# A change to a kernel

A Trainium2 kernel in raw Bass. Each change is traced through the code before it is run; then its result is given, and at the end why.

## The inputs

From the reference program:

~~~python
D_MODEL = 1024
BATCH = 1
SEQ = 1024
DEPTH = 2
N_MIX = 2
N_RWKV = (DEPTH + 1) // 2
N_ATTN = DEPTH // 2
N_VRES = max(N_RWKV - 1, 0)
RWKV_HEAD = 64
RWKV_HEADS = D_MODEL // RWKV_HEAD
DECAY_LORA = 64
ICLR_LORA = 64
VRES_LORA = 32
GATE_LORA = 128
GN_EPS = 64e-5
HEAD_DIM = 64
N_Q_HEADS = D_MODEL // HEAD_DIM
N_KV_HEADS = 4
GROUP = N_Q_HEADS // N_KV_HEADS
QKV_DIM = (N_Q_HEADS + 2 * N_KV_HEADS) * HEAD_DIM
WINDOW = 128
BLOCK = 128
ROPE_THETA = 500000.0
ROPE_DIM = HEAD_DIM // 4
D_FF = ((8 * D_MODEL // 3 + 255) // 256) * 256
RMS_EPS = 1e-6
kernel_name = "hybrid_rwkv7_swa_sink_swiglu_sandwich"
_drawn_inputs = setup_inputs
def setup_inputs(seed: int = 0) -> dict:
    key = jax.random.key(seed)
    ks = iter(jax.random.split(key, 40))
    D, H, N = D_MODEL, RWKV_HEADS, RWKV_HEAD
    nrm = lambda shape, scale: scale * jax.random.normal(next(ks), shape, jnp.float32)
    return {
        "x": nrm((BATCH, SEQ, D), 1.0),
        "norm_g": 1.0 + nrm((DEPTH, 4, D), 0.05),
        "rwkv_x_mix": jax.random.uniform(next(ks), (N_RWKV, 6, D), jnp.float32),
        "rwkv_w_rkv": nrm((N_RWKV, 3, D, D), D ** -0.5),
        "rwkv_w0": jax.random.uniform(next(ks), (N_RWKV, D), jnp.float32, -6.5, -1.5),
        "rwkv_w1": nrm((N_RWKV, D, DECAY_LORA), D ** -0.5),
        "rwkv_w2": nrm((N_RWKV, DECAY_LORA, D), 0.1 * DECAY_LORA ** -0.5),
        "rwkv_a0": nrm((N_RWKV, D), 0.1),
        "rwkv_a1": nrm((N_RWKV, D, ICLR_LORA), D ** -0.5),
        "rwkv_a2": nrm((N_RWKV, ICLR_LORA, D), 0.5 * ICLR_LORA ** -0.5),
        "rwkv_v0": 1.0 + nrm((N_VRES, D), 0.1),
        "rwkv_v1": nrm((N_VRES, D, VRES_LORA), D ** -0.5),
        "rwkv_v2": nrm((N_VRES, VRES_LORA, D), 0.5 * VRES_LORA ** -0.5),
        "rwkv_g1": nrm((N_RWKV, D, GATE_LORA), D ** -0.5),
        "rwkv_g2": nrm((N_RWKV, GATE_LORA, D), GATE_LORA ** -0.5),
        "rwkv_k_k": 0.85 + nrm((N_RWKV, D), 0.05),
        "rwkv_k_a": 1.0 + nrm((N_RWKV, D), 0.05),
        "rwkv_r_k": -0.04 + nrm((N_RWKV, H, N), 0.05),
        "rwkv_lnx_w": 1.0 + nrm((N_RWKV, D), 0.05),
        "rwkv_lnx_b": nrm((N_RWKV, D), 0.02),
        "rwkv_w_o": nrm((N_RWKV, D, D), D ** -0.5),
        "attn_w_qkv": nrm((N_ATTN, D, QKV_DIM), D ** -0.5),
        "attn_b_qkv": nrm((N_ATTN, QKV_DIM), 0.02),
        "attn_sinks": nrm((N_ATTN, N_Q_HEADS), 1.0),
        "attn_w_o": nrm((N_ATTN, N_Q_HEADS * HEAD_DIM, D), (N_Q_HEADS * HEAD_DIM) ** -0.5),
        "attn_b_o": nrm((N_ATTN, D), 0.02),
        "ffn_w_gate_up": nrm((DEPTH, D, 2 * D_FF), D ** -0.5),
        "ffn_w_down": nrm((DEPTH, D_FF, D), D_FF ** -0.5),
    }
def setup_inputs(seed=0):
    import zlib
    import numpy as np
    out = dict(_drawn_inputs(seed))
    spreads = {}
    factors = {'rwkv_w1': 8.0, 'rwkv_w2': 8.0, 'attn_sinks': 6.84}
    for name, (base, spread) in spreads.items():
        noise = np.random.default_rng([zlib.crc32(name.encode()), seed]).standard_normal(out[name].shape)
        drawn = base * np.exp(spread * noise) if base else spread * noise
        out[name] = __import__('jax').numpy.asarray(drawn.astype(out[name].dtype))
    for name, factor in factors.items():
        out[name] = (out[name] * factor).astype(out[name].dtype)
    return out
~~~

## The kernel

This version passes the check below. Parts that the changes do not touch are left out, as marked.

~~~python
from contextlib import ExitStack
import numpy as np
import concourse.bass as bass
from concourse import mybir
F32 = mybir.dt.float32
F32R = mybir.dt.float32r
ALU = mybir.AluOpType
ACT = mybir.ActivationFunctionType
AX_X = mybir.AxisListType.X
LN_EXP = "natural_log_exp_and_others"
P = 128
D = 1024
T = 1024
KT = D // P
HALF = 512
D_FF = 2816
FG = D_FF // (2 * P)
HD = 64
C = 64
NHP = D // P
# ... lines 21 to 26 left out
LN_SHIFT = 17
N_RKV, N_LORA, N_WO = 0, 24, 27
N_F0 = N_WO + 8
N_QKV = N_F0 + 6 * FG
# ... lines 31 to 36 stand in the diff
def shape_constants():
    i = np.arange(P)
    same = lambda n: (i[:, None] // n) == (i[None, :] // n)
    up = i[None, :] > i[:, None]
# ... lines 41 to 53 left out
    for h in (0, HD):
        for d in range(rope // 2):
            lo, hi = h + d, h + d + rope // 2
# ... lines 57 to 65 left out
    m0 = np.where(band & (kj >= P), 0, far).astype(np.float32)
    at = np.concatenate([cos, sin, perm, m0, m], 1).astype(np.float32)
    return base, rw, at
def build_program(nc, xT, wt, par, lora2, cbase, crw, cat, out):
    ctx = ExitStack()
    with ctx:
        def keep(stack, name, shape, dt=F32):
            return stack.enter_context(nc.sbuf_tensor(name, shape, dt))
        def sem(name):
            return ctx.enter_context(nc.semaphore(name))
        xh = keep(ctx, "xh", [P, KT, T], F32R)
        xl = keep(ctx, "xl", [P, KT, T], F32R)
# ... lines 78 to 80 left out
        sqb = keep(ctx, "sqb", [P, 2, T])
        tmp = keep(ctx, "tmp", [P, 2, T])
        cb = keep(ctx, "cb", [P, 3 * P])
        pr = keep(ctx, "pr", [P, NPAR])
        ident, ones, blk = (cb[:, i * P:(i + 1) * P] for i in range(3))
        rstd = keep(ctx, "rstd", [P, T])
        ps = ctx.enter_context(nc.psum_tensor("ps", [P, 4, T], F32))
# ... lines 88 to 94 left out
        lor = keep(s_ab, "lor", [P, 3, T])
        s_a = ExitStack()
        h = keep(s_a, "h", [P, KT, T + 1])
        xx = keep(s_a, "xx", [P, KT, T])
        ost = keep(s_a, "ost", [P, 2, T])
# ... lines 100 to 140 left out
        T0, T1, T2, T3 = (sqb[:, i // 2, (i % 2) * HALF:(i % 2) * HALF + HALF] for i in range(4))
        T4, T5, T6, T7 = (tmp[:, i // 2, (i % 2) * HALF:(i % 2) * HALF + HALF] for i in range(4))
        rkv_d = nc.dram_tensor("rkv_scratch", [3, NHP, P, T], F32).ap()
        x_d = nc.dram_tensor("x_scratch", [P, KT, T], F32).ap()
        c_in, a_in = sem("const_loaded"), sem("phase_const_loaded")
# ... lines 146 to 152 stand in the diff
        h_ready, xx_ready = sem("h_ready"), sem("shift_diff_ready")
        o_full, o_dma = [sem("spill0_full"), sem("spill1_full")], [sem("spill0_written"), sem("spill1_written")]
        lo_ready = sem("lora_ready")
        res_done = sem("residual_done")
        sg_ready, up_mul, hid_hi, hid_ready = (sem(n) for n in ("silu_ready", "hidden_ready", "hidden_hi_ready", "hidden_split"))
        dn_full, dn_evac, y_zero = sem("down_full"), sem("down_added"), sem("y_zeroed")
        st_full = [sem(f"st{i}_full") for i in range(14)]
        st_evac = [sem(f"st{i}_evac") for i in range(14)]
        dt_ready, x1_ready = sem("Dt_ready"), sem("X1_ready")
        e_ready = sem("E_ready")
        rhs_full, rhs_sbr, sa_full, sa_sbr, ds_full, s_ready = (sem(n) for n in (
            "rhs_full", "rhs_copied", "sa_full", "sa_copied", "chunk_done", "state_ready"))
        l_in, lg_in, r_in, k_in = sem("l2_loaded"), sem("l2g_loaded"), sem("r_loaded"), sem("k_loaded")
        v_in = [sem("v_loaded0"), sem("v_loaded1")]
        zw_f, za_f, mean_f, ss_f, var_f, g_f, bon_f = (sem(n + "_full") for n in ("zw", "za", "mean", "ss", "var", "g", "bonus"))
        zw_e, za_e, mean_e, ss_e, var_e, g_e, bon_e = (sem(n + "_read") for n in ("zw", "za", "mean", "ss", "var", "g", "bonus"))
        ksq_r, s_r, sm_r, P_r, ssm_r, rinv_r, prep_done, rk_r, sp_ready = (sem(n) for n in (
            "key_square", "decay_sum", "decay_sum_prev", "decays", "ss_clamped", "key_rnorm", "prep_done", "rk_ready", "state_decayed"))
        y_sb, yc_r, ysq_r, yrs_r, z_r, zhi_r, z_ready = (sem(n) for n in (
            "y_copied", "y_centred", "y_square", "y_rstd", "z_ready", "z_hi", "z_split"))
        pq_r = sem("post_params")
        y_tile, pp_r = sem("y_tile_done"), sem("prep_params")
        raw_r, rot_f, rot_r = sem("qkv_raw"), sem("rotated_full"), sem("rope_done")
        vtr_f, vtr_r, kd_r, pad_r = sem("v_transposed"), sem("v_tokens"), sem("keys_ready"), sem("kv_padded")
        s_f, sm_m, nm_r, p_r, p_n, pt_f, pt_r, o_f, o_r = (sem(n) for n in (
            "scores_full", "scores_masked", "max_ready", "probs_ready", "probs_normed",
            "pT_full", "pT_copied", "o_full", "o_hi"))
        oz_r, den_r = sem("o_split"), sem("denominators_ready")
        st_out = sem("out_written")
        class Own:
            def __init__(self, eng, s):
                self.eng, self.s, self.n, self.r = eng, s, 0, 0
            def link(self, ins):
                self.n += 1
                ins.then_inc(self.s, 1)
                self.eng.wait_ge(self.s, self.r + self.n)
        def bank(b):
            return ps[:, b // 2, (b % 2) * HALF:(b % 2) * HALF + HALF]
        def halves():
            return [(0, HALF), (HALF, T)]
        def inv_bank(s, g):
            return (2 * s + g) % 3
        def prior(s, g):
            e = 2 * s + g
            if e >= 3:
# ... lines 198 to 203 stand in the diff
        def _(sp):
            sp.dma_start(cb[:], cbase).then_inc(c_in, 16)
            sp.dma_start(pr[:], par).then_inc(c_in, 16)
            sp.dma_start(wst[:, 0, :], wt[0]).then_inc(w_dma[0], 16)
            sp.dma_start(wst[:, 1, :], wt[1]).then_inc(w_dma[1], 16)
            with sp.Fori(0, (N_ALL - 3) // 2) as i:
                for u in range(2):
                    sp.wait_ge(w_split, 2 * i + u + 1)
# ... lines 212 to 230 stand in the diff
            def load_piece(hp, pc, first):
                r = 2 * hp + pc
                if not first:
                    pool.wait_ge(prep_done, r)
# ... lines 235 to 243 left out
                pool.dma_start(rin[:], rkv_d[0, hp][:, cols]).then_inc(r_in, 16)
                pool.dma_start(kin[:], rkv_d[1, hp][:, cols]).then_inc(k_in, 16)
                pool.dma_start(vin[:, pc, :], rkv_d[2, hp][:, cols]).then_inc(v_in[pc], 16)
# ... lines 247 to 250 left out
            def merge_masks(k, a, nopr):
                for g in range(2):
# ... lines 253 to 255 left out
                    for lv in range(3):
                        ins = pool.tensor_tensor(Et[g][:, lv], Sm[a][g][:, :, 0, :],
# ... lines 258 to 273 left out
            with pool.Fori(1, NHP - 1) as hp:
                body(hp, False, False)
            body(NHP - 1, False, True)
            pool.wait_ge(z_ready, 16)
# ... lines 278 to 289 stand in the diff
            pool.memset(kd[:, :, 0:P], 0.0)
            pool.memset(vt[:, 0, :, :], 0.0).then_inc(pad_r, 1)
            for it in range(NB * NKV):
                pool.wait_ge(den_r, it + 1)
                for i in range(4):
                    p_i = sc[:, it % 3, i * 2 * P:(i + 1) * 2 * P]
                    ins = pool.tensor_scalar(p_i, p_i, st[:, it % 3, 5, i:i + 1], None, ALU.mult)
# ... lines 297 to 323 stand in the diff
                    for lo, hi in halves():
                        ins = pe.matmul(ps[:, 3, lo:hi], ones, sqb[:, kt % 2, lo:hi],
                                        start=(kt == 0), stop=(kt == KT - 1))
                    ins.then_inc(sq_used, 1)
            stats(0)
            def rkv(j, t, r):
# ... lines 330 to 336 stand in the diff
                with pe.Fori(0, 2) as i:
                    for t in range(4):
                        rkv(j, t, i)
# ... lines 340 to 346 stand in the diff
                b = bank(inv_bank(s, g))
                ps_, pg, back = prior(s, g)
                if not (back and nopr):
                    pe.wait_ge(st_evac[ps_], 2 * (k - back) + pg + 1)
                cols = slice(a * 256 + g * P, a * 256 + g * P + P)
                if s < 2:
                    hh = slice(HD * s, HD * s + HD)
                    for i, L in enumerate((Bt, Kt)):
# ... lines 355 to 453 left out
            def post(e, p, hp, pc, alone):
# ... lines 455 to 467 left out
                else:
# ... lines 469 to 472 left out
                    mm(bank(B_AUX1), l2g[:], lor[:, 2, cols], True).then_inc(g_f, 1)
# ... lines 474 to 510 left out
            pe.wait_ge(lo_ready, 3)
# ... lines 512 to 516 left out
            with pe.Fori(1, NHP - 1) as hp:
# ... lines 518 to 520 left out
                post(e, 15, NHP - 1, 1, 2)
            def project(n0, m0):
                for t in range(8):
# ... lines 524 to 537 stand in the diff
                                                start=(kt == 0 and j == 0), stop=(kt == KT - 1 and j == 2))
                    ins.then_inc(w_used, 1)
                def down(G, n, ws, cc, buf, gated):
                    pe.wait_ge(w_split, n + 1)
                    for m in range(4):
                        if cc == 0 and gated:
                            pe.wait_ge(sg_ready if m % 2 == 0 else up_mul, 2 * (G + 1) + m // 2 + 1)
                        else:
                            pe.wait_ge(dn_evac, 8 * G + 4 * cc + m - 3)
                        for kk in range(2):
                            pe.wait_ge(hid_ready, 2 * G + kk + 1)
# ... lines 549 to 553 left out
                        ins.then_inc(dn_full, 1)
                G = FG * L
                for t in range(4):
                    gate_up(n0 + t, (s0 + t) % 2, t)
                for t in range(4):
                    pe.wait_ge(sg_ready if t % 2 == 0 else up_mul, 2 * G + t // 2 + 1)
# ... lines 560 to 562 left out
                def group(g, n, buf):
                    for t in range(4):
                        pe.wait_ge(dn_evac, 8 * (g - 2) + 4 + t + 1)
                        gate_up(n + t, (s0 + t) % 2, t)
                    down(g - 1, n + 4, s0, 0, 1 - buf, True)
                    down(g - 1, n + 5, 1 - s0, 1, 1 - buf, True)
                with pe.Fori(0, (FG - 3) // 2) as i:
                    for v in range(2):
                        group(2 * i + G + 2 + v, 12 * i + n0 + 10 + 6 * v, v)
                group(G + FG - 1, n0 + 4 + 6 * (FG - 2), 0)
# ... lines 573 to 580 stand in the diff
                n = N_QKV + l
                dense(n, 0, l % 2, None, 7 * KT)
            def turn(l):
                sl = 2 + l % 2
                pe.wait_ge(mm_evac, 8 + l + 1)
# ... lines 586 to 639 left out
                if it >= 1:
                    values(it - 1)
                probs(it)
# ... lines 643 to 652 stand in the diff
            def w_round(n, r, after):
                act.wait_ge(w_dma[n % 2], 8 * r + 16 * (n // 2 + 1))
# ... lines 655 to 702 stand in the diff
                b = bank(inv_bank(s, g))
                act.wait_ge(st_full[s], 2 * k + g + 1)
                if s == 2:
                    if not (type(k) is int and k < 2):
# ... lines 707 to 716 left out
                act.activation(dst, b[:, 0:n], ACT.Copy).then_inc(st_evac[s], 1)
            def scan(f, hp, u, first):
# ... lines 719 to 723 left out
                if ph == 0:
                    act.wait_ge(rhs_full, n + 1)
                    act.activation(rhs_sb[tp, :], b[tp, 0:P], ACT.Copy).then_inc(rhs_sbr, 1)
                elif ph == 1:
# ... lines 728 to 730 left out
                    act.activation(SA[g][tp, :], b[tp, P:2 * P], ACT.Copy).then_inc(sa_sbr, 1)
            def prep(e, r, hp, pc):
                if e == 0:
# ... lines 734 to 739 left out
                    act.activation(T0, bank(B_AUX0), ACT.Sigmoid, bias=pcp[:, 0:1]).then_inc(zw_e, 1)
                    act.wait_ge(za_f, r + 1)
                    act.activation(T5, bank(B_AUX1), ACT.Sigmoid, bias=pcp[:, 1:2]).then_inc(za_e, 1)
                    act.preload_act_table_set(LN_EXP)
                    act.wait_ge(k_in, 16 * (r + 1))
                    act.activation(T6, kin[:], ACT.Square, scale=pcp[:, 2:3]).then_inc(ksq_r, 1)
# ... lines 746 to 751 left out
                else:
                    act.wait_ge(ss_e, r + 1)
                    own.link(act.activation(T6, T6, ACT.Ln, scale=float(2 ** LN_SHIFT)))
                    act.activation(T6, T6, ACT.Exp, scale=-0.5, bias=pr[:, KSH:KSH + 1]).then_inc(rinv_r, 1)
            def post(e, p, hp, pc):
                if e == 0:
                    act.wait_ge(y_tile, 4 * (p + 1))
                    act.activation(ysb[:], bank(B_Y), ACT.Copy).then_inc(y_sb, 1)
                elif e == 1:
                    act.wait_ge(yc_r, p + 1)
                    act.activation(psq, ysb[:], ACT.Square).then_inc(ysq_r, 1)
# ... lines 763 to 766 left out
                else:
                    act.wait_ge(z_r, p + 1)
                    act.activation(xh[:, hp, pc * HALF:(pc + 1) * HALF], zt, ACT.Copy).then_inc(zhi_r, 1)
# ... lines 770 to 802 left out
            n, per = own.n, 4
            with act.Fori(1, NHP - 1) as hp:
                own.r = per * hp - per
                body(hp, False, False)
            assert own.n == n + per
            own.n, own.r = n + per * (NHP - 2), 0
# ... lines 809 to 815 stand in the diff
                    if bias is None:
                        ins = act.activation(y[:, t, :], ps[:, t % 4, :], ACT.Copy)
# ... lines 818 to 828 stand in the diff
                def silu(g, i, count):
                    act.wait_ge(w_used, count)
                    if not (type(g) is int and g == 0):
                        act.wait_ge(up_mul, 2 * g + i - 1)
                    act.activation(sqb[:, i, :], ps[:, 2 * i, :], ACT.Silu).then_inc(sg_ready, 1)
                def hidden(g, i, buf):
                    act.wait_ge(up_mul, 2 * g + i + 1)
                    act.activation(hidh[:, buf, i, :], tmp[:, i, :], ACT.Copy).then_inc(hid_hi, 1)
                G = FG * L
# ... lines 838 to 845 left out
                def group(g, n, r, u, prev, buf):
# ... lines 847 to 855 left out
                    w_round(n + 6, r, (dn_full, 8 * (g - 1) + 4))
                group(G + 1, n0 + 4, 0, used + 4, (w_used, used + 4), 1)
                with act.Fori(0, (FG - 3) // 2) as i:
                    for v in range(2):
                        g = 2 * i + G + 2 + v
                        group(g, n0 + 10 + 6 * v, 12 * i, 8 * i + used + 8 + 4 * v, (dn_full, 8 * (g - 2) + 8), v)
# ... lines 862 to 875 stand in the diff
                act.wait_ge(w_used, U0 + l + 1)
                if l >= 2:
                    act.wait_ge(rot_r, l - 1)
                act.activation(tmp[:, l % 2, :], ps[:, l % 2, :], ACT.Identity,
                               bias=pr[:, BQKV + l:BQKV + l + 1]).then_inc(mm_evac, 1)
            def v_out(l):
                act.wait_ge(rot_f, l + 1)
                kv = 2 * (l - 10)
                act.activation(vt[:, 1:NB + 1, kv:kv + 2, :].rearrange("p n a b -> p n (a b)"),
                               ps[:, 2 + l % 2, :].rearrange("p (n c) -> p n c", c=P), ACT.Copy).then_inc(rot_r, 1)
# ... lines 886 to 895 left out
            def soft(it):
# ... lines 897 to 899 left out
                for i in range(4):
                    ins = act.activation(sc[:, b, i * 2 * P:(i + 1) * 2 * P], sc[:, b, i * 2 * P:(i + 1) * 2 * P], ACT.Exp,
                                         bias=st[:, b, 1, i:i + 1], accum_out=st[:, b, 2, i:i + 1])
                ins.then_inc(p_r, 1)
            def turned(it):
# ... lines 905 to 907 left out
                act.activation(pT[:].rearrange("p a b -> p (a b)"), ps[:, 2, :], ACT.Copy).then_inc(pt_r, 1)
            def o_hi(it):
                n, kv = it // NKV, it % NKV
                act.wait_ge(o_f, it + 1)
                act.activation(xh[:, 2 * kv:2 * kv + 2, n * P:(n + 1) * P],
                               bank(6 + it % 2)[:, 0:2 * P].rearrange("p (a b) -> p a b", b=P), ACT.Copy).then_inc(o_r, 1)
# ... lines 914 to 917 left out
            for it in range(IT):
                if it >= 1:
                    o_hi(it - 1)
                turned(it)
                if it + 2 < IT:
# ... lines 923 to 937 stand in the diff
            stt = dve.scalar_tensor_tensor
# ... lines 939 to 993 stand in the diff
                if s < 2:
                    dve.wait_ge(st_full[s], 2 * k + g + 1)
                    if s == 0 and not (type(k) is int and k < 2):
                        dve.wait_ge(y_tile, 2 * k - 3 + g)
                    dve.tensor_tensor(Sm[a][g][:, s].rearrange("p (i j) c -> p i (j c)", i=2),
                                      b.rearrange("p (i c) -> p i c", i=2),
                                      m_si.unsqueeze(1).to_broadcast([P, 2, 2 * P]), ALU.mult).then_inc(st_evac[s], 1)
                    if s == 1:
                        dve.wait_ge(st_evac[0], 2 * k + g + 1)
                        dve.wait_ge(st_evac[1], 2 * k + g + 1)
                        dve.tensor_tensor(Dt[g][:], Sm[a][g][:, :, 0, :], mu8.unsqueeze(1).to_broadcast([P, 2, P]),
                                          ALU.mult).then_inc(dt_ready, 1)
                        dve.wait_ge(dt_ready, 2 * k + g + 1)
                        dve.tensor_tensor(TT[a][g][:, 0], Dt[g][:], ident.unsqueeze(1).to_broadcast([P, 2, P]),
                                          ALU.add).then_inc(x1_ready, 1)
# ... lines 1009 to 1012 left out
                elif s in (6, 13):
                    dve.wait_ge(st_full[s], 2 * k + g + 1)
                    dve.tensor_tensor(tt0, tt0, b[:, 0:2 * P], ALU.add).then_inc(st_evac[s], 1)
                elif s in (9, 11):
                    dve.wait_ge(st_full[s], 2 * k + g + 1)
                    tt = TT[a][g][:].rearrange("p a b c -> p (a b c)")
                    dve.tensor_tensor(tt, tt, b, ALU.add).then_inc(st_evac[s], 1)
            def scan(f, hp, u, first):
# ... lines 1021 to 1024 left out
                if ph == 0:
# ... lines 1026 to 1033 left out
                    dve.tensor_scalar(SP[:], S[:], pe_col, None, ALU.mult).then_inc(sp_ready, 1)
# ... lines 1035 to 1043 left out
            def prep(e, r, hp, pc, after):
                if e == 0:
                    if pc == 0:
                        src = pr[:, W0:W0 + 40].rearrange("p (v h) -> p v h", h=NHP)[:, :, hp:hp + 1] if type(hp) is int else \
                            pr[:, W0:W0 + 40].rearrange("p (v h) -> p v h", h=NHP)[:, :, bass.ds(hp, 1)]
                        own.link(dve.tensor_copy(pcp[:, 0:5].unsqueeze(2), src))
                        dve.tensor_scalar(pcp[:, 5:6], pcp[:, 3:4], -1.0, 1.0, ALU.mult, ALU.add).then_inc(pp_r, 1)
# ... lines 1051 to 1079 left out
            def post(e, p, hp, pc):
                if e == 0:
                    if pc == 0:
                        src = pr[:, LNW:LNW + 16].rearrange("p (v h) -> p v h", h=NHP)
                        src = src[:, :, hp:hp + 1] if type(hp) is int else src[:, :, bass.ds(hp, 1)]
# ... lines 1085 to 1087 left out
                elif e == 1:
# ... lines 1089 to 1093 left out
                    dve.tensor_tensor(zt, zt, bank(B_AUX1), ALU.mult).then_inc(z_r, 1)
                else:
                    dve.wait_ge(zhi_r, p + 1)
                    cols = slice(pc * HALF, pc * HALF + HALF)
                    dve.tensor_tensor(xl[:, hp, cols], zt, xh[:, hp, cols].bitcast(F32), ALU.subtract).then_inc(z_ready, 1)
# ... lines 1099 to 1125 left out
            dve.wait_ge(lo_ready, 3)
# ... lines 1127 to 1139 left out
            with dve.Fori(1, NHP - 1) as hp:
                own.r = per * hp - per
                body(hp, False, False)
            assert own.n == n + per, own.n - n
            own.n, own.r = n + per * (NHP - 2), 0
            body(NHP - 1, False, True)
            for e in range(3):
# ... lines 1147 to 1155 stand in the diff
                def hidden(g, i):
                    dve.wait_ge(sg_ready, 2 * g + i + 1)
                    dve.wait_ge(w_used, used(g, i))
                    dve.tensor_tensor(tmp[:, i, :], sqb[:, i, :], ps[:, 2 * i + 1, :], ALU.mult).then_inc(up_mul, 1)
                def hidden_lo(g, i, buf):
                    dve.wait_ge(hid_hi, 2 * g + i + 1)
                    dve.tensor_tensor(hidl[:, buf, i, :], tmp[:, i, :], hidh[:, buf, i, :].bitcast(F32),
                                      ALU.subtract).then_inc(hid_ready, 1)
                def used(g, i):
                    return (N_F0 if L == 0 else N_F0 + 4 * FG + 20) + 4 * (g - G) + 2 * i + 2
                def add(g, m):
                    dve.wait_ge(dn_full, 8 * g + m + 1)
                    dve.tensor_tensor(y[:, m, :], y[:, m, :], ps[:, m % 4, :], ALU.add).then_inc(dn_evac, 1)
# ... lines 1169 to 1175 left out
                dve.wait_ge(y_zero, L + 1)
                def group(g, n, buf):
# ... lines 1178 to 1185 left out
                    for m in range(4):
                        add(g - 1, m)
                    w_lo(n + 6, s0)
                    for m in range(4, 8):
                        add(g - 1, m)
                group(G + 1, n0 + 4, 1)
                with dve.Fori(0, (FG - 3) // 2) as i:
                    for v in range(2):
# ... lines 1194 to 1209 stand in the diff
                dve.wait_ge(rot_f, l + 1)
                own.link(dve.tensor_tensor(b, rot, sinT, ALU.mult))
                own.link(dve.tensor_tensor(raw, raw, cosT, ALU.mult))
                if l < 8:
                    own.link(dve.tensor_tensor(raw, raw, b, ALU.add))
                    dve.tensor_scalar(q[:, l, :], raw, SCALE, None, ALU.mult).then_inc(rot_r, 1)
                else:
                    kv = 2 * (l - 8)
                    dve.tensor_tensor(kd[0:HD, kv, P:], raw[0:HD, :], b[0:HD, :], ALU.add).then_inc(kd_r, 1)
                    dve.tensor_tensor(kd[HD:P, kv + 1, P:], raw[HD:P, :], b[HD:P, :], ALU.add).then_inc(rot_r, 1)
# ... lines 1220 to 1225 left out
            def masked(it):
# ... lines 1227 to 1232 left out
                dve.tensor_tensor(s3, ps[:, it % 2, :].rearrange("p (i c) -> p i c", c=2 * P),
                                  msk[min(n, 1)].unsqueeze(1).to_broadcast([P, 4, 2 * P]), ALU.add).then_inc(sm_m, 1)
# ... lines 1235 to 1239 left out
                dve.tensor_tensor(st[:, b, 3, :], st[:, b, 1, :], sk, ALU.add).then_inc(nm_r, 1)
# ... lines 1241 to 1245 left out
            def o_lo(it):
# ... lines 1247 to 1249 left out
                dve.tensor_tensor(xl[:, 2 * kv:2 * kv + 2, dst], bank(6 + it % 2)[:, 0:2 * P].rearrange("p (a b) -> p a b", b=P),
                                  xh[:, 2 * kv:2 * kv + 2, dst].bitcast(F32), ALU.subtract).then_inc(oz_r, 1)
# ... lines 1252 to 1258 left out
                if it + 2 < IT:
                    masked(it + 2)
                if it >= 1:
                    o_lo(it - 1)
# ... lines 1263 to 1273 stand in the diff
        k, n = w.shape
        return w.reshape(k // P, P, n // P, P).transpose(2, 1, 0, 3).reshape(n // P, P, -1)
    def wide(w):
        return np.concatenate([w, np.zeros((w.shape[0], P - w.shape[1]), w.dtype)], 1)
    def ffn(L):
        gu, dn = tiles(f["ffn_w_gate_up"][L]), f["ffn_w_down"][L]
        dn = dn.reshape(FG, 2, P, 2, HALF).transpose(0, 3, 2, 1, 4).reshape(FG, 2, P, T)
# ... lines 1281 to 1306 left out
    xT = f["x"][0].T.reshape(KT, P, T).transpose(1, 0, 2)
# ... lines 1308 to 1321 left out
~~~

## The check

Each version is built for the chip and then run in the instruction-level simulator with its race detector on. The run must end, and the outputs must be finite and agree with the reference within bounds. A version can fail by a data race, a semaphore race, a deadlock, NaN or inf, wrong values, a read of memory that it has not written, or a refusal by the build. The simulator fills memory that was never written with NaN and refuses most reads of bytes that still belong to an earlier tile.

## Change 1, to the kernel above

~~~diff
--- before.py
+++ after.py
@@ -31,6 +31,7 @@
 N_AO = N_QKV + 12
 N_F1 = N_AO + 8
 N_ALL = N_F1 + 6 * FG
+MIX_LAST = (7, 15, 23, 24, 25)
 G0, MIX, W0, A0, KK, KA, RK, LNW, LNB = 0, 64, 112, 120, 128, 136, 144, 152, 160
 BQKV, BO, SINK, EPS_RMS, EPS_GN, KSH = 168, 180, 188, 204, 205, 206
 NPAR = 207
@@ -146,7 +147,11 @@
         w_dma = [sem("w_loaded0"), sem("w_loaded1")]
         w_hi, w_split, w_used = sem("w_hi_ready"), sem("w_split_ready"), sem("w_tile_used")
         mm_evac = sem("tile_evacuated")
+        x_first = [sem(f"x_part{i}_loaded") for i in range(4)]
         x_in, x_out = sem("x_loaded"), sem("x_saved")
+        x_odd, x_used, xx_odd = sem("x_odd_split_ready"), sem("x_tile_used"), sem("shift_diff_odd_ready")
+        acc_sq, acc_done, sum_full = sem("y_square_ready"), sem("y_squares_added"), sem("y_sum_full")
+        scaled, res_odd = sem("y_scaled"), sem("residual_odd_done")
         sq_ready, sq_used, rs_ready = sem("square_ready"), sem("square_used"), sem("rstd_ready")
         xn_ready, xhi_ready, x_ready = sem("normed_ready"), sem("x_hi_ready"), sem("x_split_ready")
         act_own, dve_own, pool_own = sem("scalar_step"), sem("vector_step"), sem("pool_step")
@@ -198,6 +203,10 @@
                 return (e - 3) // 2, (e - 3) % 2, 0
             e = {0: 27, 1: 25, 2: 26}[e]
             return e // 2, e % 2, 1
+        def xs(kt):
+            return (tmp if kt % 4 < 2 else sqb)[:, kt % 2, :]
+        def wait_x(eng, n):
+            eng.wait_ge(x_odd if n % 2 else x_ready, n // 2 + 1)
         B_SC, B_Y, B_AUX0, B_AUX1 = 3, 4, 5, 6
         block = ctx.enter_context(nc.Block())
         @block.sync
@@ -212,19 +221,38 @@
                     sp.dma_start(wst[:, u, :], wt[2 * i + 2 + u]).then_inc(w_dma[u], 16)
             sp.wait_ge(w_split, N_ALL - 2)
             sp.dma_start(wst[:, 0, :], wt[N_ALL - 1]).then_inc(w_dma[0], 16)
+            for kt in range(KT):
+                sp.wait_ge(res_odd if kt % 2 else res_done, KT // 2 * 3 + kt // 2 + 1)
+                sp.dma_start(out[:, kt, :], x[:, kt, :]).then_inc(st_out, 16)
+            sp.wait_ge(st_out, 16 * KT)
         @block.gpsimd
         def _(pool):
             own = Own(pool, pool_own)
-            pool.dma_start(h[:, :, 1:T + 1], xT).then_inc(x_in, 16)
+            for i in range(4):
+                pool.dma_start(h[:, 2 * i:2 * i + 2, 1:T + 1], xT[:, 2 * i:2 * i + 2, :]).then_inc(x_first[i], 16)
             own.link(pool.memset(h[:, :, 0:1], 0.0))
-            for kt in range(KT):
+            def lo_part(b, kt):
+                pool.wait_ge(xhi_ready, b + kt + 1)
+                pool.tensor_tensor(xl[:, kt, :], xs(kt), xh[:, kt, :].bitcast(F32), ALU.subtract).then_inc(x_odd, 1)
+            def lo_odd(b):
+                for kt in range(1, KT, 2):
+                    lo_part(b, kt)
+            for kt in range(1, KT, 2):
                 pool.wait_ge(h_ready, kt + 1)
-                pool.tensor_tensor(xx[:, kt, :], h[:, kt, 0:T], h[:, kt, 1:T + 1], ALU.subtract).then_inc(xx_ready, 1)
-            with pool.Fori(0, 12) as i:
-                for u in range(2):
-                    pool.wait_ge(o_full[u], i + 1)
-                    pool.dma_start(rkv_d.rearrange("a b p t -> (a b) p t")[2 * i + u], ost[:, u, :]).then_inc(o_dma[u], 16)
-            pool.wait_ge(x_ready, 6 * KT)
+                pool.tensor_tensor(xx[:, kt, :], h[:, kt, 0:T], h[:, kt, 1:T + 1], ALU.subtract).then_inc(xx_odd, 1)
+                if kt >= 3:
+                    lo_part(0, kt - 2)
+            lo_part(0, KT - 1)
+            for j in range(3):
+                with pool.Fori(0, 4) as i:
+                    for u in range(2):
+                        pool.wait_ge(o_full[u], i + 4 * j + 1)
+                        pool.dma_start(rkv_d[j][2 * i + u], ost[:, u, :]).then_inc(o_dma[u], 16)
+                lo_odd(KT * (j + 1))
+            for j in (4, 5):
+                lo_odd(KT * j)
+            wait_x(pool, 6 * KT - 2)
+            wait_x(pool, 6 * KT - 1)
             pool.wait_ge(o_dma[0], 16 * 12)
             pool.wait_ge(o_dma[1], 16 * 12)
             pool.dma_start(cr[:], crw).then_inc(a_in, 16)
@@ -278,12 +306,23 @@
             pool.wait_ge(ds_full, 16 * NHP)
             pool.wait_ge(e_ready, 2 * 32)
             pool.dma_start(x[:], xT).then_inc(x_in, 16)
-            def ffn_zero(L):
-                pool.wait_ge(res_done, KT * (2 * L + 1))
+            def residual_odd(i):
+                for kt in range(1, KT, 2):
+                    pool.wait_ge(scaled, KT * i + kt)
+                    pool.tensor_tensor(x[:, kt, :], x[:, kt, :], y[:, kt, :], ALU.add).then_inc(res_odd, 1)
+            def ffn_zero(i):
+                pool.wait_ge(res_done, KT // 2 * (i + 1))
+                pool.wait_ge(res_odd, KT // 2 * (i + 1))
                 pool.memset(y[:], 0.0).then_inc(y_zero, 1)
+            pool.wait_ge(x_in, 16)
+            residual_odd(0)
+            lo_odd(6 * KT)
             ffn_zero(0)
-            pool.wait_ge(res_done, KT * 2)
+            residual_odd(1)
+            pool.wait_ge(res_done, KT // 2 * 2)
+            pool.wait_ge(res_odd, KT // 2 * 2)
             pool.dma_start(x_d, x[:]).then_inc(x_out, 16)
+            lo_odd(7 * KT)
             pool.wait_ge(x_out, 16)
             pool.wait_ge(xn_ready, KT * 2)
             pool.dma_start(ca[:], cat).then_inc(a_in, 16)
@@ -297,27 +336,34 @@
                 ins.then_inc(p_n, 1)
             pool.wait_ge(oz_r, NB * NKV)
             pool.dma_start(x[:], x_d).then_inc(x_in, 16)
-            ffn_zero(1)
-            for kt in range(KT):
-                pool.wait_ge(res_done, KT * 3 + kt + 1)
-                pool.dma_start(out[:, kt, :], x[:, kt, :]).then_inc(st_out, 16)
-            pool.wait_ge(st_out, 16 * KT)
+            pool.wait_ge(x_in, 32)
+            residual_odd(2)
+            lo_odd(8 * KT)
+            ffn_zero(2)
+            residual_odd(3)
         @block.tensor
         def _(pe):
             pe.wait_ge(c_in, 32)
-            def dense(n, r, slot, free, xb):
+            def dense(n, r, slot, free, xb, count_x=False):
                 pe.wait_ge(w_split, n + r + 1)
                 if free is not None:
                     pe.wait_ge(mm_evac, free + r)
                 for kt in range(KT):
                     if xb is not None:
-                        pe.wait_ge(x_ready, xb + kt + 1)
+                        wait_x(pe, xb + kt)
                     for j, (a, b) in enumerate(((wh, xh), (wh, xl), (wl, xh))):
                         for lo, hi in halves():
                             ins = pe.matmul(ps[:, slot, lo:hi], a[:, n % 2, kt * P:(kt + 1) * P],
                                             b[:, kt, lo:hi], start=(kt == 0 and j == 0),
                                             stop=(kt == KT - 1 and j == 2))
+                    if count_x and kt < KT - 1:
+                        ins.then_inc(x_used, 1)
                 ins.then_inc(w_used, 1)
+            def stats_y(i):
+                pe.wait_ge(acc_done, (KT - 1) * (i + 1))
+                for lo, hi in halves():
+                    ins = pe.matmul(ps[:, 3, lo:hi], ones, rstd[:, lo:hi], start=True, stop=True)
+                ins.then_inc(sum_full, 1)
             def stats(nn):
                 for kt in range(KT):
                     pe.wait_ge(sq_ready, KT * nn + kt + 1)
@@ -330,7 +376,7 @@
                 n = 8 * j + t
                 if n >= 4:
                     pe.wait_ge(o_full[t % 2], (n - 4) // 2 + 1 + 2 * r)
-                dense(n, 4 * r, t % 4, None, KT * j)
+                dense(n, 4 * r, t % 4, None, KT * j, True)
             for t in range(8):
                 rkv(0, t, 0)
             for j in (1, 2):
@@ -340,7 +386,7 @@
             for j in range(3):
                 n = N_LORA + j
                 pe.wait_ge(o_full[n % 2], (n - 4) // 2 + 1)
-                dense(n, 0, n % 4, None, KT * (3 + j))
+                dense(n, 0, n % 4, None, KT * (3 + j), True)
             def mm(o, a, b, start, stop=True):
                 return pe.matmul(o, a, b, start=start, stop=stop, skip_group_check=True)
             def stage(s, g, k, a, nopr):
@@ -524,14 +570,14 @@
                     dense(n0 + t, 0, t % 4, m0 + t - 3 if t >= 4 else None, None)
             pe.wait_ge(z_ready, 16)
             project(N_WO, 0)
+            stats_y(0)
             stats(1)
-            stats(2)
             def ffn(L, n0, xb):
                 s0 = n0 % 2
                 def gate_up(n, ws, t):
                     pe.wait_ge(w_split, n + 1)
                     for kt in range(KT):
-                        pe.wait_ge(x_ready, xb + kt + 1)
+                        wait_x(pe, xb + kt)
                         for j, (a, b) in enumerate(((wh, xh), (wh, xl), (wl, xh))):
                             for lo, hi in halves():
                                 ins = pe.matmul(ps[:, t, lo:hi], a[:, ws, kt * P:(kt + 1) * P], b[:, kt, lo:hi],
@@ -573,8 +619,8 @@
                 down(G + FG - 1, n0 + 6 * FG - 2, s0, 0, 0, False)
                 down(G + FG - 1, n0 + 6 * FG - 1, 1 - s0, 1, 0, False)
             ffn(0, N_F0, 6 * KT)
-            stats(3)
-            stats(4)
+            stats_y(1)
+            stats(2)
             def qkv(l):
                 if l >= 2:
                     pe.wait_ge(mm_evac, 8 + l - 1)
@@ -643,10 +689,10 @@
             values(IT - 1)
             pe.wait_ge(oz_r, IT)
             project(N_AO, 20)
-            stats(5)
-            stats(6)
+            stats_y(2)
+            stats(3)
             ffn(1, N_F1, 8 * KT)
-            stats(7)
+            stats_y(3)
         @block.scalar
         def _(act):
             own = Own(act, act_own)
@@ -655,48 +701,50 @@
                 if after:
                     act.wait_ge(*after)
                 act.activation(wh[:, n % 2, :], wst[:, n % 2, :], ACT.Copy).then_inc(w_hi, 1)
-            def squares(nn, src, ready):
+            def squares(nn, src):
                 for kt in range(KT):
-                    if ready:
-                        act.wait_ge(ready[0], ready[1] + (kt + 1 if ready[2] else 0))
+                    if nn == 0:
+                        act.wait_ge(x_first[kt // 2], 16)
+                    else:
+                        act.wait_ge(res_odd if kt % 2 else res_done, KT // 2 * (nn - 1) + kt // 2 + 1)
                     if KT * nn + kt >= 2:
                         act.wait_ge(sq_used, KT * nn + kt - 1)
                     act.activation(sqb[:, kt % 2, :], src(kt), ACT.Square).then_inc(sq_ready, 1)
-            def root(nn, after):
+            def square_y(i, t, ready):
+                act.wait_ge(*ready)
+                if t >= 3:
+                    act.wait_ge(acc_done, (KT - 1) * i + t - 2)
+                act.activation(sqb[:, t % 2, :] if t else rstd[:], y[:, t, :], ACT.Square).then_inc(acc_sq, 1)
+            def root(summed, after):
                 act.preload_act_table_set(LN_EXP)
-                act.wait_ge(sq_used, KT * nn + KT)
+                act.wait_ge(*summed)
                 if after:
                     act.wait_ge(*after)
                 own.link(act.activation(rstd[:], ps[:, 3, :], ACT.Ln, bias=pr[:, EPS_RMS:EPS_RMS + 1], scale=1.0 / D))
                 act.activation(rstd[:], rstd[:], ACT.Exp, scale=-0.5).then_inc(rs_ready, 1)
-            def x_round(b):
+            def x_round(b, used=None):
                 for kt in range(KT):
                     act.wait_ge(xn_ready, b + kt + 1)
-                    act.activation(xh[:, kt, :], tmp[:, kt % 2, :], ACT.Copy).then_inc(xhi_ready, 1)
+                    if used is not None:
+                        act.wait_ge(*((x_used, (KT - 1) * (used - 1) + kt + 1) if kt < KT - 1 else (w_used, used)))
+                    act.activation(xh[:, kt, :], xs(kt), ACT.Copy).then_inc(xhi_ready, 1)
             act.wait_ge(c_in, 32)
             w_round(0, 0, None)
-            squares(0, lambda kt: h[:, kt, 1:T + 1], (x_in, 16, False))
-            root(0, None)
-            def spill(n, r):
-                w_round(n + 1, 4 * r, (w_used, n + 4 * r) if n >= 1 else None)
-                act.wait_ge(w_used, n + 4 * r + 1)
-                if n >= 2:
-                    act.wait_ge(o_dma[n % 2], 32 * r + 16 * (n // 2))
-                act.activation(ost[:, n % 2, :], ps[:, n % 4, :], ACT.Copy).then_inc(o_full[n % 2], 1)
+            squares(0, lambda kt: h[:, kt, 1:T + 1])
+            root((sq_used, KT), None)
             x_round(0)
-            for t in range(8):
-                spill(t, 0)
-            for j in (1, 2):
-                x_round(KT * j)
-                with act.Fori(0, 2) as i:
-                    for t in range(4):
-                        spill(8 * j + t, i)
-            for j, f in enumerate((ACT.Tanh, ACT.Copy, ACT.Sigmoid)):
-                n = N_LORA + j
-                x_round(KT * (3 + j))
-                w_round(n + 1, 0, (w_used, n))
+            for n in range(N_LORA + 3):
+                w_round(n + 1, 0, (w_used, n) if n >= 1 else None)
+                if n in MIX_LAST:
+                    x_round(KT * (MIX_LAST.index(n) + 1), n + 1)
                 act.wait_ge(w_used, n + 1)
-                act.activation(lor[:, j, :], ps[:, n % 4, :], f).then_inc(lo_ready, 1)
+                if n < N_LORA:
+                    if n >= 2:
+                        act.wait_ge(o_dma[n % 2], 16 * (n // 2))
+                    act.activation(ost[:, n % 2, :], ps[:, n % 4, :], ACT.Copy).then_inc(o_full[n % 2], 1)
+                else:
+                    f = (ACT.Tanh, ACT.Copy, ACT.Sigmoid)[n - N_LORA]
+                    act.activation(lor[:, n - N_LORA, :], ps[:, n % 4, :], f).then_inc(lo_ready, 1)
             def evac(s, g, k, a):
                 if s not in (2, 3, 4, 7, 8, 10, 12):
                     return
@@ -809,7 +857,7 @@
             body(NHP - 1, False, True)
             for e in range(4):
                 post(e, 15, NHP - 1, 1)
-            def project(n0, m0, used, bias):
+            def project(i, n0, m0, used, bias):
                 for t in range(8):
                     w_round(n0 + t + 1, 0, (w_used, used + t))
                     act.wait_ge(w_used, used + t + 1)
@@ -818,11 +866,11 @@
                     else:
                         ins = act.activation(y[:, t, :], ps[:, t % 4, :], ACT.Identity, bias=pr[:, bias + t:bias + t + 1])
                     ins.then_inc(mm_evac, 1)
-            project(N_WO, 0, N_WO, None)
-            squares(1, lambda kt: y[:, kt, :], (mm_evac, 0, True))
-            root(1, None)
-            squares(2, lambda kt: x[:, kt, :], (res_done, 0, True))
-            root(2, (res_done, KT))
+                    square_y(i, t, (mm_evac, m0 + t + 1))
+            project(0, N_WO, 0, N_WO, None)
+            root((sum_full, 1), None)
+            squares(1, lambda kt: x[:, kt, :])
+            root((sq_used, 2 * KT), (scaled, KT))
             x_round(6 * KT)
             def ffn(L, n0, used):
                 s0 = n0 % 2
@@ -862,14 +910,15 @@
                 g = G + FG - 1
                 group(g, n0 + 4 + 6 * (FG - 2), 0, used + 4 * (FG - 1), (dn_full, 8 * (g - 2) + 8), 0)
                 w_round(n0 + 6 * FG - 1, 0, (dn_full, 8 * (g - 1) + 8))
-                if L == 0:
-                    w_round(n0 + 6 * FG, 0, (dn_full, 8 * g + 4))
+                for m in range(8):
+                    if m == 4 and L == 0:
+                        w_round(n0 + 6 * FG, 0, (dn_full, 8 * g + 4))
+                    square_y(2 * L + 1, m, (dn_evac, 8 * g + m + 1))
             U0 = N_F0 + 4 * FG
             ffn(0, N_F0, N_F0)
-            squares(3, lambda kt: y[:, kt, :], (dn_evac, 8 * FG, False))
-            root(3, (xn_ready, 7 * KT))
-            squares(4, lambda kt: x[:, kt, :], (res_done, KT, True))
-            root(4, (res_done, 2 * KT))
+            root((sum_full, 2), None)
+            squares(2, lambda kt: x[:, kt, :])
+            root((sq_used, 3 * KT), (scaled, 2 * KT))
             x_round(7 * KT)
             def heads_in(l):
                 w_round(N_QKV + l + 1, 0, (w_used, U0 + l) if l >= 1 else (dn_full, 8 * FG))
@@ -923,15 +972,13 @@
                     soft(it + 2)
             o_hi(IT - 1)
             act.wait_ge(oz_r, IT)
-            project(N_AO, 20, U0 + 12, BO)
-            squares(5, lambda kt: y[:, kt, :], (mm_evac, 20, True))
-            root(5, None)
-            squares(6, lambda kt: x[:, kt, :], (res_done, 2 * KT, True))
-            root(6, (res_done, 3 * KT))
+            project(2, N_AO, 20, U0 + 12, BO)
+            root((sum_full, 3), None)
+            squares(3, lambda kt: x[:, kt, :])
+            root((sq_used, 4 * KT), (scaled, 3 * KT))
             x_round(8 * KT)
             ffn(1, N_F1, U0 + 20)
-            squares(7, lambda kt: y[:, kt, :], (dn_evac, 16 * FG, False))
-            root(7, (xn_ready, 9 * KT))
+            root((sum_full, 4), None)
         @block.vector
         def _(dve):
             own = Own(dve, dve_own)
@@ -939,55 +986,64 @@
             def w_lo(n, ws):
                 dve.wait_ge(w_hi, n + 1)
                 dve.tensor_tensor(wl[:, ws, :], wst[:, ws, :], wh[:, ws, :].bitcast(F32), ALU.subtract).then_inc(w_split, 1)
-            def x_split(b, make, used):
+            def x_split(b, make):
                 def lo(kt):
                     dve.wait_ge(xhi_ready, b + kt + 1)
-                    dve.tensor_tensor(xl[:, kt, :], tmp[:, kt % 2, :], xh[:, kt, :].bitcast(F32), ALU.subtract).then_inc(x_ready, 1)
-                if used:
-                    dve.wait_ge(*used)
+                    dve.tensor_tensor(xl[:, kt, :], xs(kt), xh[:, kt, :].bitcast(F32), ALU.subtract).then_inc(x_ready, 1)
                 for kt in range(KT):
-                    if b + kt >= 2:
-                        dve.wait_ge(x_ready, b + kt - 1)
+                    if b + kt >= 4:
+                        wait_x(dve, b + kt - 4)
                     make(kt).then_inc(xn_ready, 1)
-                    if kt >= 1:
-                        lo(kt - 1)
-                lo(KT - 1)
+                    if kt >= 2 and kt % 2 == 0:
+                        lo(kt - 2)
+                lo(KT - 2)
             def g_col(c, kt):
                 return pr[:, c + kt:c + kt + 1]
             def normed(gc):
                 def make(kt):
-                    return stt(out=tmp[:, kt % 2, :], in0=x[:, kt, :], scalar=g_col(gc, kt), in1=rstd[:], op0=ALU.mult, op1=ALU.mult)
+                    return stt(out=xs(kt), in0=x[:, kt, :], scalar=g_col(gc, kt), in1=rstd[:], op0=ALU.mult, op1=ALU.mult)
                 return make
-            def residual(i, gc, nn, ready):
-                dve.wait_ge(rs_ready, nn + 1)
+            def add_square(i, t):
+                dve.wait_ge(acc_sq, KT * i + t + 1)
+                if t > 1:
+                    dve.wait_ge(acc_done, (KT - 1) * i + t - 1)
+                dve.tensor_tensor(rstd[:], rstd[:], sqb[:, t % 2, :], ALU.add).then_inc(acc_done, 1)
+            def residual(i, gc, ready):
+                dve.wait_ge(rs_ready, 2 * i + 2)
                 if ready:
                     dve.wait_ge(*ready)
-                for kt in range(KT):
-                    own.link(stt(out=y[:, kt, :], in0=y[:, kt, :], scalar=g_col(gc, kt), in1=rstd[:], op0=ALU.mult, op1=ALU.mult))
-                    dve.tensor_tensor(x[:, kt, :], x[:, kt, :], y[:, kt, :], ALU.add).then_inc(res_done, 1)
+                for j in range(KT // 2):
+                    for kt in (2 * j + 1, 2 * j):
+                        stt(out=y[:, kt, :], in0=y[:, kt, :], scalar=g_col(gc, kt), in1=rstd[:], op0=ALU.mult, op1=ALU.mult).then_inc(scaled, 1)
+                    dve.wait_ge(scaled, KT * i + 2 * j + 2)
+                    dve.tensor_tensor(x[:, 2 * j, :], x[:, 2 * j, :], y[:, 2 * j, :], ALU.add).then_inc(res_done, 1)
             w_lo(0, 0)
             dve.wait_ge(rs_ready, 1)
             dve.wait_ge(pool_own, 1)
-            for kt in range(KT):
+            def first_norm(kt):
                 stt(out=h[:, kt, 1:T + 1], in0=h[:, kt, 1:T + 1], scalar=g_col(G0, kt), in1=rstd[:],
                     op0=ALU.mult, op1=ALU.mult).then_inc(h_ready, 1)
+                if kt % 2 == 0:
+                    dve.wait_ge(h_ready, kt + 1)
+                    dve.tensor_tensor(xx[:, kt, :], h[:, kt, 0:T], h[:, kt, 1:T + 1], ALU.subtract).then_inc(xx_ready, 1)
             def mixed(j):
                 def make(kt):
-                    dve.wait_ge(xx_ready, kt + 1)
-                    return stt(out=tmp[:, kt % 2, :], in0=xx[:, kt, :], scalar=g_col(MIX + KT * j, kt), in1=h[:, kt, 1:T + 1],
+                    if j == 0 and kt + 2 < KT:
+                        first_norm(kt + 2)
+                    if j == 0:
+                        dve.wait_ge(xx_odd if kt % 2 else xx_ready, kt // 2 + 1)
+                        dve.wait_ge(h_ready, kt + 1)
+                    return stt(out=xs(kt), in0=xx[:, kt, :], scalar=g_col(MIX + KT * j, kt), in1=h[:, kt, 1:T + 1],
                                op0=ALU.mult, op1=ALU.add)
                 return make
-            x_split(0, mixed(0), None)
-            for t in range(8):
-                w_lo(t + 1, (t + 1) % 2)
-            for j in (1, 2):
-                x_split(KT * j, mixed(j), (w_used, 8 * j))
-                with dve.Fori(0, 2) as i:
-                    for t in range(4):
-                        w_lo(4 * i + 8 * j + t + 1, (t + 1) % 2)
-            for j in range(3):
-                x_split(KT * (3 + j), mixed(3 + j), (w_used, N_LORA + j))
-                w_lo(N_LORA + j + 1, (N_LORA + j + 1) % 2)
+            first_norm(0)
+            first_norm(1)
+            x_split(0, mixed(0))
+            for n in range(N_LORA + 3):
+                w_lo(n + 1, (n + 1) % 2)
+                if n in MIX_LAST:
+                    j = MIX_LAST.index(n) + 1
+                    x_split(KT * j, mixed(j))
             def evac(s, g, k, a):
                 b = bank(inv_bank(s, g))
                 tt0 = TT[a][g][:, 0].rearrange("p a b -> p (a b)")
@@ -1147,9 +1203,11 @@
                 post(e, 15, NHP - 1, 1)
             for t in range(8):
                 w_lo(N_WO + t + 1, (N_WO + t + 1) % 2)
-            residual(0, G0 + KT, 1, (x_in, 32))
+                if t >= 1:
+                    add_square(0, t)
+            residual(0, G0 + KT, (x_in, 16))
             dve.wait_ge(rs_ready, 3)
-            x_split(6 * KT, normed(G0 + 2 * KT), None)
+            x_split(6 * KT, normed(G0 + 2 * KT))
             def ffn(L, n0):
                 s0 = n0 % 2
                 G = FG * L
@@ -1194,16 +1252,17 @@
                         group(2 * i + G + 2 + v, 12 * i + n0 + 10 + 6 * v, v)
                 group(G + FG - 1, n0 + 4 + 6 * (FG - 2), 0)
                 w_lo(n0 + 6 * FG - 1, 1 - s0)
-                for m in range(4):
+                for m in range(8):
+                    if m == 4 and L == 0:
+                        w_lo(n0 + 6 * FG, s0)
                     add(G + FG - 1, m)
-                if L == 0:
-                    w_lo(n0 + 6 * FG, s0)
-                for m in range(4, 8):
-                    add(G + FG - 1, m)
+                    if m >= 2:
+                        add_square(2 * L + 1, m - 1)
+                add_square(2 * L + 1, 7)
             ffn(0, N_F0)
-            residual(1, G0 + 3 * KT, 3, None)
+            residual(1, G0 + 3 * KT, None)
             dve.wait_ge(rs_ready, 5)
-            x_split(7 * KT, normed(G0 + 4 * KT), None)
+            x_split(7 * KT, normed(G0 + 4 * KT))
             def rotate(l):
                 raw, rot, b = tmp[:, l % 2, :], ps[:, 2 + l % 2, :], sqb[:, l % 2, :]
                 dve.wait_ge(mm_evac, 8 + l + 1)
@@ -1263,11 +1322,13 @@
             o_lo(IT - 1)
             for t in range(8):
                 w_lo(N_AO + t + 1, (N_AO + t + 1) % 2)
-            residual(2, G0 + 5 * KT, 5, (x_in, 48))
+                if t >= 1:
+                    add_square(2, t)
+            residual(2, G0 + 5 * KT, (x_in, 32))
             dve.wait_ge(rs_ready, 7)
-            x_split(8 * KT, normed(G0 + 6 * KT), None)
+            x_split(8 * KT, normed(G0 + 6 * KT))
             ffn(1, N_F1)
-            residual(3, G0 + 7 * KT, 7, None)
+            residual(3, G0 + 7 * KT, None)
 def lay_out(i):
     f = {k: np.asarray(v) for k, v in i.items()}
     def tiles(w):
~~~

### Trace

1. Inventory, in diff order.
- Constants: adds `MIX_LAST = (7, 15, 23, 24, 25)`.
- Semaphores: adds `x_first[4]`, `x_odd`, `x_used`, `xx_odd`, `acc_sq`, `acc_done`, `sum_full`, `scaled`, `res_odd`. Helpers `xs(kt)` (four slots: tmp 0/1, sqb 0/1) and `wait_x`.
- Sync: takes over the `out` stores.
- GpSimd: input load in four DMAs; odd `xx` tiles; odd `xl` tiles through `lo_part`/`lo_odd`; the spill loop of 12 trips becomes three loops of 4 with `lo_odd` after each; odd residual tiles.
- PE: `wait_x`, `x_used` counts, `stats_y` replaces the y statistics in PSUM slot 3.
- ScalarE: `squares`, `square_y`, `root`, `x_round` with `used`; the spill and LoRA loops merge into one loop over n = 0..26, with `x_round` inside at `MIX_LAST`.
- VectorE: `x_split` with four slots and even `lo` only, `add_square`, `residual`, `first_norm`, a merged weight loop.

2. Input load and first squares. ScalarE waits `x_first[kt // 2], 16`, one semaphore per DMA, so two DMAs in flight never share a count. The pool memset writes only column 0 of `h`, the DMAs columns 1 to T. VectorE reads column 0 after `pool_own` 1. `root((sq_used, KT), None)` needs the ones-matmuls of all 8 tiles, so sqb is free before `rs_ready` reaches 1 and VectorE can write `xs(2)` there. Nothing is left open here.

3. Do the first-norm and first split steps make progress? VectorE runs `first_norm(0)`, `first_norm(1)`, then make(0) calls `first_norm(2)`, make(1) calls `first_norm(3)`, and so on.
- make(1) needs `xx_odd` 1: pool kt=1 needs `h_ready` 2, present.
- make(3) needs `xx_odd` 2: pool kt=3 needs `h_ready` 4, given in make(1).
- make(5) first waits `wait_x(1)`, x_odd >= 1: pool does `lo_part(0, 1)` right after its kt=3 difference, needing `xhi_ready` 2. ScalarE reaches that with `xn_ready` 2. It arrives.
- make(7) needs x_odd 2 (`lo_part(0, 3)`, after pool kt=5, `h_ready` 6 from make(3)) and `xx_odd` 4 (`h_ready` 8 from make(5)).
- Then `lo_part(0, 5)` and `lo_part(0, 7)`: x_odd = 4. x_ready = 4.
The first batch completes.

4. Slot reuse in that batch. make(4) rewrites tmp 0 after `wait_x(0)`, x_ready >= 1. That increment is on the `lo(0)` instruction, which itself waited for `xhi_ready` 1, so both readers of the slot have finished.

5. Tiles 0 to 6 of the first projection. PE waits `w_split` n+1 in `dense` and, for n >= 4, `o_full[t % 2]` >= (n-4)//2+1 in `rkv`. ScalarE, at n: `w_round(n + 1, ...)` after `w_used` n, then `w_used` n+1, then the Copy that increments `o_full[n % 2]`. Pool at j=0 takes them in order: i=0,u=0 is tile 0 and i=3,u=0 is tile 6. After tile 6, `o_full[0]` = 4 and `o_full[1]` = 3 (tiles 1, 3, 5).

6. Tile 7: does ScalarE spill it before or after the next rounding? The loop body reads, in order, `w_round(n + 1, ...)`, then `if n in MIX_LAST: x_round(KT * (MIX_LAST.index(n) + 1), n + 1)`, then `act.wait_ge(w_used, n + 1)` and the Copy with `o_full`. 7 is in `MIX_LAST`, so `x_round(8, 8)` comes whole, all eight tiles, before the fourth `o_full[1]` increment.

7. What does `x_round(8, 8)` need? Tile kt waits `xn_ready` 8+kt+1 and `x_used` 49+kt+1 (or `w_used` 8 for kt=7). PE tile 7 brings x_used to 50..56 and needs only `w_split` 8, `o_full[1]` >= 2 and the first batch, so that side is met.
`xn_ready` comes from VectorE `x_split(8, mixed(1))`, entered after `w_lo(8, 0)`; `w_round(8)` precedes `x_round`, so that is reached.
- kt=0..3: `wait_x` of 4, 5, 6, 7: x_ready 3 and 4, x_odd 3 and 4. All are met; `lo(0)` follows make(2).
- kt=4: `wait_x(8)`: x_ready >= 5, given by `lo(0)`, which needs `xhi_ready` 9. It arrives; `lo(2)` follows make(4).
- kt=5: `wait_x(9)`: x_odd >= 5. This is pool's `lo_part(8, 1)`.

8. Where is pool then? Its text is `for j in range(3): with pool.Fori(0, 4) as i: ... pool.wait_ge(o_full[u], i + 4 * j + 1) ...` and only after that Fori, `lo_odd(KT * (j + 1))`. At j=0, i=3, u=1 it waits `o_full[1]` >= 4. `o_full[1]` is 3, and the fourth comes from tile 7's Copy, which stands behind `x_round(8, 8)` on ScalarE.

9. The cycle, closed with numbers:
- Pool waits `o_full[1]` 4, needs ScalarE's tile 7 Copy.
- ScalarE is in `x_round(8, 8)` at kt=5, waits `xn_ready` 14, needs VectorE make(5).
- VectorE waits x_odd 5, needs pool's `lo_part(8, 1)`, behind its own wait.
Could another engine raise any of these? `x_odd` is incremented only in `lo_part`, `o_full` only in the ScalarE spill, `xn_ready` only in `x_split`. Each engine runs its own instruction stream with its own program counter, as the Trainium skill's architecture page states, so the wait blocks the later `lo_part` in pool's stream. No timing escapes: with four slots, tiles 13 to 15 of the batch cannot be made before odd tile 9 is split. Had the old two-slot split been kept wholly on VectorE, pool would not be in the chain.

10. Remaining places, briefly. `stats_y` writes `ps[:, 3, ...]` after `acc_done` 7(i+1), which follows `square_y` having read tile 7, itself after slot 3's evacuations. Fused sums use rstd written by ScalarE (t=0) and read after `acc_sq`. The `out` stores move to sync with waits on `res_done`/`res_odd` 12 + kt//2 + 1. The SBUF additions are nil; only semaphores are added.

11. Weighing. Before tile 7 no unordered access showed. The three-engine cycle at tile 7 is certain on every schedule and comes early in the run, ahead of the residual and y-sum changes. The forecast is that the kernel stops there with every engine waiting.

Verdict before the run: it deadlocks (chance of passing: 3 in 100).

### Result

The version deadlocked.

~~~text
DeadlockException: Deadlock detected!
simulate(): machine quiescent with 52 timeline(s) still parked — deadlock:
  core 0 I-10619: parked on SemWait { wait: SyncWait { sync_type: semaphore, id: 125, ant_name: Some("normed_ready"), wait_mode: sem_ge_imm, wait_value: Some(14), wait_reg: None }, receive_overhead_ns: 4 }
  core 0 I-1262: parked on SemWait { wait: SyncWait { sync_type: semaphore, id: 114, ant_name: Some("x_odd_split_ready"), wait_mode: sem_ge_imm, wait_value: Some(5), wait_reg: None }, receive_overhead_ns: 29 }
~~~

## Trying a fix

Step 9 found this cycle: `normed_ready` 14 is ScalarE's wait in `x_round(8, 8)`, `x_odd_split_ready` 5 VectorE's before make(5). Both match. The message prints two of 52 timelines, so the pool wait is not shown. Pool must run `lo_odd` before tile 7's `o_full`.

~~~diff
--- before.py
+++ after.py
@@ -244,10 +244,12 @@
                     lo_part(0, kt - 2)
             lo_part(0, KT - 1)
+            def save(j, t):
+                pool.wait_ge(o_full[t % 2], 4 * j + t // 2 + 1)
+                pool.dma_start(rkv_d[j][t], ost[:, t % 2, :]).then_inc(o_dma[t % 2], 16)
             for j in range(3):
-                with pool.Fori(0, 4) as i:
-                    for u in range(2):
-                        pool.wait_ge(o_full[u], i + 4 * j + 1)
-                        pool.dma_start(rkv_d[j][2 * i + u], ost[:, u, :]).then_inc(o_dma[u], 16)
+                for t in range(7):
+                    save(j, t)
                 lo_odd(KT * (j + 1))
+                save(j, 7)
             for j in (4, 5):
                 lo_odd(KT * j)
~~~

Tiles 0 to 6 of each projection are copied before ScalarE enters the next `x_round`, so pool reaches `lo_odd` without needing tile 7, and stores tile 7 after it. Tiles 15 and 23 are cured alike. Counts of `o_full` and `o_dma` stay the same; tile 9 waits for tile 7's store, which no longer waits on anything later. The remaining risk is a fault in the residual and y-sum code, which has not yet run, or in left-out scratch uses of `rstd`. Chance of passing: 82 in 100.

The patched version passed the check.

The run confirms the cure at tiles 7, 15 and 23, and the later parts pass too (not run on a chip). It gives up the rolled `Fori` and an early store of tile 7. Two corrections: "VectorE's before make(5)" is not settled, since TensorE waits for the same count in projection tile 8, at input tile 9, and I-1262 is likelier its own, its number being far below that of ScalarE's wait, while VectorE's code stands after ScalarE's; "must" is too strong, as `x_round` could also follow the Copy.

## Why change 1 failed

The rule is semaphore order in the code: a wait cannot be met by an increment that stands, through other engines, behind that same wait.

Before the change VectorE made every low part `xl` itself, and no `xl` work stood behind GpSimd's spill loop. ScalarE also copied tile 7 out before the next `x_round`.

The Trainium skill's hang guide lists unsatisfiable semaphore waits as a cause of hangs, so a chip would hang too (not run).

The trace in hindsight. The forecast was right. Step 6 decided it, by reading that `x_round` precedes the tile 7 Copy, and step 8 set that against GpSimd's loop. The failing run settles two of the three counts of step 9 that never came, though not which engine holds the second printed wait. GpSimd's wait for `o_full[1]` 4 is not printed; it rests on the code and on the patch that passed. The early order in steps 2 to 4 agrees with that run reaching tile 7. Step 10's later places were not reached by it; the patched version ran through them and passed. The trace named no second fault, and none showed.

To carry over. When work is moved to another engine's queue and placed there behind waits, check whether any of those waits depends, through the other engines, on that same work.
